# A change to a kernel

A Trainium2 kernel in raw Bass. Each change is traced through the code before it is run; then its result is given, and at the end why.

## The inputs

From the reference program:

~~~python
D_MODEL = 1024
BATCH = 1
SEQ = 512
DEPTH = 2
HEAD_DIM = 64
N_HEADS_A = 8
N_HEADS_B = 8
WIDTH_A = N_HEADS_A * HEAD_DIM
WIDTH_B = N_HEADS_B * HEAD_DIM
DILATED_CONFIGS = ((128, 1), (512, 4), (2048, 16))
SEG = 128
Q_BLOCK = 128
RET_HEADS = 4
RET_QK_DIM = D_MODEL // RET_HEADS
RET_V_DIM = 2 * D_MODEL // RET_HEADS
RET_CHUNK = 128
MLP_HIDDEN = 4 * D_MODEL
RMS_EPS = 1e-6
GN_EPS = 1e-6
EVEN_IN = 3 * WIDTH_A + 3 * WIDTH_B + N_HEADS_B
ODD_IN = 6 * D_MODEL
N_EVEN = (DEPTH + 1) // 2
N_ODD = DEPTH // 2
kernel_name = "hybrid_dilated_fox_retention_trunk"
_drawn_inputs = setup_inputs
def setup_inputs(seed: int = 0) -> dict:
    key = jax.random.key(seed)
    ks = jax.random.split(key, 12)
    f32 = jnp.float32
    out_scale = (2.0 * DEPTH) ** -0.5
    def dense(k, shape, fan_in, scale=1.0):
        return jax.random.normal(k, shape, f32) * (scale * fan_in ** -0.5)
    return {
        "x": jax.random.normal(ks[0], (BATCH, SEQ, D_MODEL), f32),
        "norm_mix_g": 1.0 + 0.02 * jax.random.normal(ks[1], (DEPTH, D_MODEL), f32),
        "norm_ffn_g": 1.0 + 0.02 * jax.random.normal(ks[2], (DEPTH, D_MODEL), f32),
        "even_w_in": dense(ks[3], (N_EVEN, D_MODEL, EVEN_IN), D_MODEL),
        "even_b_f": 2.0 + 0.5 * jax.random.normal(ks[4], (N_EVEN, N_HEADS_B), f32),
        "even_w_out": dense(ks[5], (N_EVEN, WIDTH_A + WIDTH_B, D_MODEL), WIDTH_A + WIDTH_B, out_scale),
        "odd_w_in": dense(ks[6], (N_ODD, D_MODEL, ODD_IN), D_MODEL),
        "odd_w_out": dense(ks[7], (N_ODD, 2 * D_MODEL, D_MODEL), 2 * D_MODEL, out_scale),
        "ffn_w_in": dense(ks[8], (DEPTH, D_MODEL, MLP_HIDDEN), D_MODEL),
        "ffn_w_out": dense(ks[9], (DEPTH, MLP_HIDDEN, D_MODEL), MLP_HIDDEN, out_scale),
        "final_g": 1.0 + 0.02 * jax.random.normal(ks[10], (D_MODEL,), f32),
    }
def setup_inputs(seed=0):
    import zlib
    import numpy as np
    out = dict(_drawn_inputs(seed))
    spreads = {}
    factors = {'norm_mix_g': 3.677, 'norm_ffn_g': 3.289, 'final_g': 2.927}
    for name, (base, spread) in spreads.items():
        noise = np.random.default_rng([zlib.crc32(name.encode()), seed]).standard_normal(out[name].shape)
        drawn = base * np.exp(spread * noise) if base else spread * noise
        out[name] = jnp.asarray(drawn.astype(out[name].dtype))
    for name, factor in factors.items():
        out[name] = (out[name] * factor).astype(out[name].dtype)
    return out
~~~

## The kernel

This version passes the check below. Parts that the changes do not touch are left out, as marked.

~~~python
from contextlib import ExitStack
import numpy as np
import concourse.bass as bass
from concourse import mybir
F32 = mybir.dt.float32
F32R = mybir.dt.float32r
BF16 = mybir.dt.bfloat16
F16 = mybir.dt.float16
ALU = mybir.AluOpType
ACT = mybir.ActivationFunctionType
P = 128
S = 512
D = 1024
TT = S // P
KT = D // P
HD = 64
# ... lines 17 to 34 left out
PRODUCTS = ((0, True, (-1, 6), (-1, 2), (1, 0), False),
# ... lines 36 to 48 left out
SECTION = {section: n for n, section in enumerate(SECTIONS)}
# ... lines 50 to 59 left out
USE = {key: n for n, key in enumerate(USES)}
PRODUCT_KEYS = [(*section, v) for section in SECTIONS if section != ("qk", 0)
                for v in (QK_VALUES if section[0] == "qk" else values_of(*section))]
PRODUCT_COUNT = {key: n for n, key in enumerate(PRODUCT_KEYS)}
SUM_COUNT = {(section, v): 16 * n + 16 for v in (T1, T2, T3, T4)
             for n, section in enumerate(x for x in SECTIONS if x != ("qk", 0) and (x != ("qk", 2) or v in (T3, T4)))}
TILES = {}
for _n, _section in enumerate(SECTIONS):
# ... lines 68 to 77 left out
def load_tile(key):
    return TILES[key[:2]][loads_of(*key[:2]).index(key[2])]
# ... lines 80 to 84 left out
        _loads[load_tile(_key)] += 2 if _section[0] == "qk" else 1
# ... lines 86 to 114 left out
def split_count(kind, n, part, half):
    if kind == "qk" and n:
        i = QK_VALUES.index(part)
# ... lines 118 to 121 left out
    return TILES["qk", n][tile], slice(256 * cols, 256 * cols + 256)
# ... lines 123 to 130 left out
def out_added(p, i, t=1):
    return 14 * p + OUT_ADDS[p].index((i, t)) + 1
# ... lines 133 to 138 left out
E_PANELS = [("v", 0), ("qk", 0), ("qk", 1), ("qk", 2), ("v", 1), ("qk", 3), ("out", 0), ("out", 1)]
# ... lines 140 to 145 left out
def e_job_of(pair, which):
    panel = {0: 1, 1: 2, 2: 3, 3: 5}[pair // 2]
    return e_first_job(panel) + 2 * (pair % 2) + which
def e_lev(job):
    return e_aev(job) - (4 if job < e_first_job(4) else 8)
def e_aev(job):
    return job + 1 if job < GATE_JOB else job
STEPS = {7: [(0, None, None, None)],
         8: [(1, 0, None, None)],
         9: [(2, 1, 0, None)],
         10: [(3, 2, 1, None)],
         11: [(4, 3, 2, 0)],
         12: [(5, 4, 3, None)],
         13: [(6, 5, 4, 1)],
         14: [(7, 6, 5, None)],
         15: [(8, 7, 6, 2)],
         16: [(9, 8, 7, None)],
         17: [(10, 9, None, 3)],
         18: [(11, 10, None, None)],
         21: [(None, None, 8, None)],
         22: [(12, 11, 9, None)],
         23: [(13, 12, 10, 4)],
         24: [(14, 13, 11, None), (15, 14, 12, 5)]}
# ... lines 169 to 175 stand in the diff
UNITS = ((3,), (2,), (1, 0))
ORDER = (3, 2, 1, 0)
# ... lines 178 to 184 stand in the diff
    return h - 1 if h < 8 else h - 2
def early_split(j):
    return j - 1 in STEPS and STEPS[j - 1][0][0] is not None and j < LAST_KEY
def landed_count(h):
    return OWN.index(h) + 1 if h in OWN else h + 1 - sum(own < h for own in OWN)
def value_count(j):
    return j if j < 4 else j - 13
def out_bank(j):
    return {27: 2, 28: 3}.get(j, j % 2)
def value_order(h):
    return (3, 2, 1, 0) if h % 2 else (0, 1, 2, 3)
def trunk(nc, x_in, norm_mix_g, norm_ffn_g, even_w_in, even_b_f, even_w_out, odd_w_in, odd_w_out,
          ffn_w_in, ffn_w_out, final_g, c_ident, c_causal, c_delta, c_lncount, c_decay, out, negc_dram):
    gains = [norm_mix_g[0:1, :], norm_ffn_g[0:1, :], norm_mix_g[1:2, :], norm_ffn_g[1:2, :],
             final_g.rearrange("(a d) -> a d", a=1)]
    x_tiles = x_in.rearrange("b (t p) d -> (b t) p d", p=P)
    out_tiles = out.rearrange("b (t p) d -> (b t) p d", p=P)
    w_even = even_w_in[0]
    w_eout = even_w_out[0]
    w_odd = odd_w_in[0]
    w_oout = odd_w_out[0]
    with ExitStack() as ctx:
        def sb(name, shape, dt=F32):
            return ctx.enter_context(nc.sbuf_tensor(name, shape, dt))
        def sem(name):
            return ctx.enter_context(nc.semaphore(name))
# ... lines 211 to 258 left out
        k_stack = arena_q[:, 2048:4096].rearrange("p (s h n) -> p s h n", s=2, h=2)
        k_lo = [part.rearrange("p (h n) -> p h n", h=2) for part in (x_q[:, 3 * D:4 * D], gain_q[:, :])]
        ROWS = (slice(0, HD), slice(HD, P))
# ... lines 262 to 308 left out
        def residual_part(i, t):
            rows, cols = PRODUCTS[i][4]
            return x[:, 2 * rows + t, 512 * cols:512 * cols + 512]
        def out_part_of(i, t):
            rows, cols = PRODUCTS[i][4]
            return x[:, 2 * (1 - rows) + t, 512 * cols:512 * cols + 512]
# ... lines 315 to 334 left out
        decay = (arena[:, 2048:2560], gain[:, 0:512])
        y_even = arena[:, 2048:4096].rearrange("p (k n) -> p k n", k=4)
        y_odd = arena[:, 8192:10240].rearrange("p (k n) -> p k n", k=4)
        third_tmp = arena[:, 0:1024].rearrange("p (k n) -> p k n", k=4)
        out_ring = [[arena_q[:, o:o + 1024].rearrange("p (k n) -> p k n", k=4) for o in parts]
                    for parts in ((5120, 7168), (4096, 6144), (0, 1024))]
        rv_parts = [arena_q[:, o:o + 2048].rearrange("p (t n) -> p t n", t=TT) for o in (4096, 6144)]
        rv_f = arena[:, 6144:8192].rearrange("p (t n) -> p t n", t=TT)
        ATT_OFF = (0, 512, 896, 1152)
        QK_BANK = (2, 3, 0, 1)
        oT = [arena_r[:, 0:8, :], arena_r[:, 8:16, :]]
        bank = [ctx.enter_context(nc.psum_tensor(f"bank{i}", [P, 512], F32)) for i in range(5)]
        pv = ctx.enter_context(nc.psum_tensor("pv", [P, 1024], F32))
        bank += [pv[:, 0:512], pv[:, 512:1024], ctx.enter_context(nc.psum_tensor("bank7", [P, 512], F32))]
        def parts_of(h):
            if h in OWN:
                return parts_own[OWN.index(h)]
            return parts_f if h >= 8 and h % 2 == 0 else parts_r
# ... lines 353 to 359 stand in the diff
            o = UNIT_AT[u] + P * UNIT_BLOCKS[u]
            return parts_of(h)[:, o:o + P * UNIT_BLOCKS[u]]
        raw_landed = [sem(f"raw_landed{c}") for c in range(4)]
        hi_split = sem("hi_split")
        lo_split = sem("lo_split")
        job_done = sem("job_done")
        aev = sem("aev")
        lev = sem("lev")
        last_key = sem("last_key")
        dev = sem("dev")
        x_landed = [sem(f"x_landed{t}") for t in range(TT)]
        ident_landed = sem("ident_landed")
        const_landed = sem("const_landed")
        wf_landed = sem("wf_landed")
        gain_landed = sem("gain_landed")
        first_gain = sem("first_gain")
        decay_landed = [sem(f"decay_landed{n}") for n in range(2)]
        mask_made = sem("mask_made")
# ... lines 378 to 396 left out
        var_ready = sem("var_ready")
        rstd_ready = sem("rstd_ready")
        xn_ready = sem("xn_ready")
        xnT_done = sem("xnT_done")
        hT_hi = sem("hT_hi")
        hT_lo = sem("hT_lo")
        gate_low = sem("gate_low")
        gate_abs = sem("gate_abs")
        gate_min = sem("gate_min")
        gate_exp = sem("gate_exp")
        gate_ln = sem("gate_ln")
        negc_ready = sem("negc_ready")
        negc_saved = sem("negc_saved")
        table_tmp = sem("table_tmp")
        table_ready = sem("table_ready")
        bias_landed = [sem(f"bias_landed{i}") for i in range(2)]
        score_done = sem("score_done")
        logit_ready = sem("logit_ready")
# ... lines 415 to 423 stand in the diff
        o_summed = sem("o_summed")
        pv_done = sem("pv_done")
        rden_ready = sem("rden_ready")
        o_norm = sem("o_norm")
        oT_done = sem("oT_done")
        oT_hi = sem("oT_hi")
        oT_lo = sem("oT_lo")
        m_landed = [sem(f"m_landed{i}") for i in range(8)]
        m_hi = sem("m_hi")
        m_lo = sem("m_lo")
        t_made = {v: [sem(f"t_made_{v}_{half}") for half in range(2)] for v in (T1, T2, T3, T4)}
        h_copied = sem("h_copied")
        hs_hi = sem("hs_hi")
        hs_lo = sem("hs_lo")
        h_summed = sem("h_summed")
        part_copied = [sem(f"part_copied{n}") for n in range(3)]
        m_relu = sem("m_relu")
        last_relu = sem("last_relu")
# ... lines 442 to 482 left out
        def _(sp):
            def load_x(t):
                sp.dma_start(x[:, t, :], x_tiles[t]).then_inc(x_landed[t], 16)
            def quarter(n, c, srcs):
                if n == 0:
                    pass
                else:
                    sp.wait_ge(lo_split, 4 * n + c - 3)
                for e, src in enumerate(srcs):
                    dst = raw[:, c, e, :]
                    if len(src.shape) == 3:
                        dst = dst.rearrange("p (w n) -> p w n", w=2)
                    sp.dma_start(dst, src).then_inc(raw_landed[c], 16)
# ... lines 496 to 500 left out
            def panel(n, srcs):
                for c in range(4):
                    quarter(n, c, srcs[2 * c:2 * c + 2])
            def e_panel(n):
                kind, i = E_PANELS[n]
                if kind == "v":
                    return plain(w_even, 0, 3 * WA * i + 2 * WA)
                if kind == "qk":
                    return query_key(w_even, 3 * WA * (i // 2) + 256 * (i % 2), WA)
                return plain(w_eout, 0, 512 * i)
            load_x(0)
            first = e_panel(0)
            quarter(0, 0, first[0:2])
            quarter(0, 1, first[2:4])
            load_x(1)
            for c in range(2, 4):
                quarter(0, c, first[2 * c:2 * c + 2])
            load_x(2)
            load_x(3)
            with nc.allow_non_contiguous_dma(reason="eight biases, one a partition"):
                for dst, src in ((causal[:, :], c_causal), (delta, c_delta), (lncount, c_lncount),
                                 (bias_f[:, :], even_b_f.rearrange("a f -> f a"))):
                    sp.dma_start(dst, src).then_inc(const_landed, 16)
# ... lines 524 to 541 stand in the diff
                        turn_parts(0)
                    if v is not None and v + 1 < NHEAD:
                        turn_parts(v + 1)
            panel(1, e_panel(1))
            panel(2, e_panel(2))
# ... lines 547 to 557 stand in the diff
            def split_done(key, half):
                sp.wait_ge(m_lo, split_count(*key, half))
            def added_by(section, values, half):
                for value in values:
                    sp.wait_ge(t_made[value][half], SUM_COUNT[section, value])
            def tile_free(key, half):
                kind, n, part = key
                if (kind, n) == ("mlp", 0):
                    tile = load_tile(key)
                    if tile < 2:
                        sp.wait_ge(lo_split, 4 * (PAN_O - 1) + 2 * tile + half + 1)
                    else:
                        sp.wait_ge(job_done, JOB_O - 4)
                    return
                before = SECTIONS[SECTION[kind, n] - 1]
                if before[0] == "qk" and before[1] and part in ("B12", B22):
                    added_by(before, (T4,), half)
                    split_done((*before, T3 if part == "B12" else T4), half)
                elif before[0] == "qk":
# ... lines 577 to 586 left out
            def block_in(key):
# ... lines 588 to 590 left out
                for half in range(2):
                    tile_free(key, half)
                    dst = raws[tile][:, 1024 * half:1024 * half + 1024].rearrange("p (k n) -> p k n", k=2)
                    if kind == "qk":
                        r0 = 512 * k + 256 * half
                        for kk in range(2):
                            src = w_odd[r0 + P * kk:r0 + P * kk + P, 0:2 * D].rearrange("p (w n) -> p w n", w=2)
                            sp.dma_start(dst[:, kk].rearrange("p (w n) -> p w n", w=2),
# ... lines 599 to 609 left out
                    sp.dma_start(dst, src).then_inc(m_landed[2 * tile + half], 16)
# ... lines 611 to 613 left out
            for t in range(2):
                sp.wait_ge(xn_ready, 16 + 2 * t + 1)
                sp.dma_start(out_tiles[token_tile(4, t)], xn_end[:, t, :]).then_inc(out_saved[t], 16)
            sp.wait_ge(tile_scaled, 1)
            sp.dma_start(out_tiles[token_tile(4, 2)][:, 512:D], xn_last[:, 0, 512:D]).then_inc(out_saved[0], 16)
            sp.wait_ge(first_done, 1)
            sp.dma_start(out_tiles[token_tile(4, 2)][:, 0:512], xn_last[:, 0, 0:512]).then_inc(out_saved[0], 16)
            sp.wait_ge(first_done, 2)
            sp.dma_start(out_tiles[token_tile(4, TT - 1)][:, 0:512], xn_last[:, 1, 0:512]).then_inc(out_saved[1], 16)
            sp.wait_ge(out_saved[0], 16 * 3)
            sp.wait_ge(out_saved[1], 16 * 3)
        @block.tensor
        def _(pe):
# ... lines 627 to 642 left out
            def first_stage(g, i):
# ... lines 644 to 647 left out
                if g % CHUNKS == 0:
                    if op in (S1, S4, S2, S3):
                        pe.wait_ge(hs_lo, 4 * (norm - 1) + (S1, S4, S2, S3).index(op) + 1)
                    else:
                        pe.wait_ge(hT_lo, ht_count(norm, *{A11: (1, 0), A12: (1, 1), A22: (3, 1)}[op]))
                for b in range(2):
# ... lines 654 to 681 left out
                    for m in range(2):
# ... lines 683 to 686 left out
                        for k in range(4):
# ... lines 688 to 691 left out
                            for n, (p, q) in enumerate(PASSES):
# ... lines 693 to 698 left out
            def second_stage(g, i, t, turned=None):
# ... lines 700 to 711 left out
                for k in range(4):
# ... lines 713 to 721 left out
                    for n, (a, b) in enumerate(PASSES):
# ... lines 723 to 725 left out
                if (g, i, t) == (2 * CHUNKS - 1, 6, 1):
                    pe.wait_ge(last_relu, 2 * g + 2)
                    for f, cols in enumerate((LOW, HIGH)):
                        for k in range(4):
                            for n, (a, b) in enumerate(PASSES):
# ... lines 731 to 746 left out
                for _ in range(count):
                    pe.matmul(bank[1][:, :], zeros[:, 0:P], zeros, start=True, stop=True)
            pe.wait_ge(zeros_made, 1)
            keep_busy(WARM_UP)
            pe.wait_ge(ident_landed, 16)
            pe.wait_ge(first_gain, 16)
            pe.transpose(bank[0][:, 0:KT], gain_rows, ident[0:KT, 0:KT]).then_inc(gain_turned, 1)
            keep_busy(2)
            pe.wait_ge(gain_col, 1)
            for k in range(KT):
                mm = pe.transpose(bank[2 + k // 4][:, P * (k % 4):P * (k % 4) + P],
                                  gain_cols[:, k:k + 1].to_broadcast([P, P]), ident[:, :])
                if k % 4 == 3:
                    mm.then_inc(gain_spread, 1)
            keep_busy(3)
            def scores_unit(h, u):
                q = 3 * h + u
                ready = ((4 * h - 1), 4 * h, 4 * h + 1)[u]
                if ready > 0:
# ... lines 766 to 773 stand in the diff
                if h == 0 and u == 0:
                    pe.wait_ge(k_zeros, 4)
                for tb in UNITS[u]:
                    n = P * (tb + 1)
                    tokens = slice(P * tb, P * tb + P)
                    pe.matmul(dst[:, col:col + n], q_stack[:, st, head, tokens], k_stack[:, st, head, 0:n],
                              start=True, stop=False)
                    mm = pe.matmul(dst[:, col:col + n], q_stack[:, st, head, tokens], k_lo[st][:, head, 0:n],
                                   start=False, stop=True)
                    col += n
                mm.then_inc(score_done, 1)
            def gather_values(h):
                if h:
                    pe.wait_ge(o_summed, h)
                pe.wait_ge(value_last, 4 if h < 8 else 8)
                for u in range(3):
                    pe.wait_ge(*landed(h, u))
                    block = UNIT_AT[u]
                    for tb in UNITS[u]:
                        for s in range(tb + 1):
                            hi = turned_of(h)[:, block:block + P]
                            lo = turned_of(h)[:, block + P * UNIT_BLOCKS[u]:block + P * UNIT_BLOCKS[u] + P]
# ... lines 796 to 808 left out
            def out_part(j, ks):
                n = 6 + (j - e_first_job(6)) // 4
                w, t = (n + 1) % 2, (j - e_first_job(6)) % 4
                for k in ks:
# ... lines 813 to 816 left out
                    for i, (a, b) in enumerate(PASSES):
# ... lines 818 to 821 left out
            def e_job_free(j):
# ... lines 823 to 829 left out
                elif p < 25:
                    pe.wait_ge(lev, e_lev(p) + (p == LAST_KEY))
# ... lines 832 to 864 left out
            def project(j, k, stat, mov):
                if k == 0:
                    e_job_free(j)
                for i, (a, b) in enumerate(PASSES):
# ... lines 869 to 881 left out
            mm.then_inc(job_done, 1)
            def k_tile(j, k):
                n = (j - 1) // 4
                q, w = j - e_first_job(n), (n + 1) % 2
                if n >= 6:
                    if k == 0 and j < 27:
                        e_job_free(j)
                    if k == 0 and j >= 27:
                        pe.wait_ge(logit_ready, 4 * NHEAD - (2 if j == 27 else 0))
                    out_part(j, [k])
                    return
                if q == 0 and k % 2 == 0:
                    pe.wait_ge(lo_split, 4 * n + k // 2 + 1)
                if E_PANELS[n][0] == "v":
                    project(j, k, lambda k, a: hT[a][:, k, P * q:P * q + P], lambda k, b: panel_part(w, b, k))
                else:
                    c = 256 * (q % 2) + P * (q // 2)
                    project(j, k, lambda k, a: panel_part(w, a, k)[:, c:c + P], lambda k, b: hT[b][:, k, :])
# ... lines 900 to 907 stand in the diff
                pieces = 10 * len(steps)
                for i, (j, k) in enumerate(jobs_k):
                    k_tile(j, k)
                    for n in range(i * pieces // len(jobs_k), (i + 1) * pieces // len(jobs_k)):
                        attention(*steps[n // 10], n % 10)
            for j in range(GATE_JOB + 1, 25):
                beside(STEPS.get(j - 1, []), [(j, k) for k in range(KT)])
            last = STEPS[24]
            beside(last[0:1], [(25, 0), (25, 1), (25, 2), (25, 3)])
            beside(last[1:2], [(25, 4), (26, 0), (26, 1), (26, 2), (26, 3)])
            beside(TAIL[0:1], [(26, 4), (25, 5), (26, 5), (27, 0), (27, 1), (27, 2)])
            beside(TAIL[1:2], [(27, 3), (27, 4), (27, 5), (28, 0), (28, 1), (28, 2)])
            beside(TAIL[2:3], [(28, 3), (28, 4)])
            beside(TAIL[3:4], [(28, 5)])
            for j in range(25, 29):
                out_part(j, range(EARLY_KT, KT))
            for j in range(29, 33):
                e_job_free(j)
# ... lines 926 to 933 left out
            def qk_part(h, q, part, tokens, waits):
                use = USE["qk", h, part]
                first = QK_BANK[q]
                for k in range(4):
                    if waits:
                        w_ready(use, k)
                    for i, (a, b) in enumerate(PASSES):
                        stat = w_slots[use_slot(use)][:, a, k, P * q:P * q + P]
                        if tokens is None:
# ... lines 943 to 968 left out
            def r_qk(h):
                for i, (op, value, to) in enumerate(QK_ORDER):
                    use = USE["qk", h, i // 2]
                    for m in range(2):
# ... lines 973 to 996 left out
                        for k in range(4):
                            for n, (p, q) in enumerate(PASSES):
# ... lines 999 to 1002 left out
            def r_scores(h):
                for s in range(4):
# ... lines 1005 to 1009 left out
                    for k in range(2):
                        for i, (a, b) in enumerate(PASSES):
# ... lines 1012 to 1015 left out
            def value_gate(h, i, tiles=range(2)):
# ... lines 1017 to 1019 left out
                if h == 0 and op in (S1, S4, S2, S3):
                    pe.wait_ge(hs_lo, 4 + (S1, S4, S2, S3).index(op) + 1)
                for b in tiles:
# ... lines 1023 to 1040 left out
                    for k in range(4):
                        if b == 0:
                            w_ready(use, k)
                        for n, (p, q) in enumerate(PASSES):
# ... lines 1045 to 1049 left out
            def r_values(h, t):
# ... lines 1051 to 1053 left out
                for s in range(t + 1):
                    pe.wait_ge(v_lo, 4 * h + s + 1)
                    o = ATT_OFF[s] + P * (t - s)
                    for i, (a, b) in enumerate(PASSES):
# ... lines 1058 to 1072 left out
            TURNS = {(0, 0, 0): 3, (0, 0, 6): 2, (0, 1, 3): 1, (1, 0, 2): 0}
            def out_product(p, i, t):
# ... lines 1075 to 1087 left out
                for m, (k, n) in enumerate(order):
                    if (i, t, m) in TURNS:
                        turn_tile(h, TURNS[i, t, m])
# ... lines 1091 to 1134 left out
        def _(act):
            def split(n, c, slot, first_job=None):
                if first_job is not None:
                    act.wait_ge(job_done, first_job)
                act.wait_ge(raw_landed[c], 32 * n + 32)
                nc.scalar.activation(panel_quarter(slot, 0, c), raw[:, c], ACT.Copy).then_inc(hi_split, 1)
# ... lines 1141 to 1208 left out
            def h_sum_hi(norm, op):
                act.wait_ge(s_made, sums_of(norm) + (S1, S2, S4, S3).index(op) + 1)
# ... lines 1211 to 1227 left out
            def qk_value_hi(n, value):
                i = QK_VALUES.index(value)
                use, (tile, cols) = USE["qk", n, i // 2], qk_source(n, value)
# ... lines 1231 to 1239 left out
                        act.wait_ge(m_landed[2 * tile + half], LANDED["qk", n, QK_LOAD[value]])
# ... lines 1241 to 1276 left out
            def operand_hi(g, i):
# ... lines 1278 to 1284 left out
                else:
                    act.wait_ge(s_made, sums_of(2 * (g // CHUNKS) + 1) + 4 * (g % CHUNKS + 1) + (S1, S2, S4, S3).index(op) + 1)
# ... lines 1287 to 1394 left out
            split(0, 0, 1)
            split(0, 1, 1)
            hT_parts(0, 0, (0,))
            square_sum(0, 1)
            split(0, 2, 1)
            hT_parts(0, 0, (1,))
            split(0, 3, 1)
# ... lines 1402 to 1410 left out
            def exps(h, tbs):
                for tb in tbs:
                    c = ORDER.index(tb)
# ... lines 1414 to 1422 left out
            def parts_hi(g, u):
                act.wait_ge(prob_ready, 4 * g + (1, 2, 4)[u])
                if same_parts_before(g) is not None:
                    act.wait_ge(*landed(same_parts_before(g), u))
                o, n = OFF[UNITS[u][0]], P * UNIT_BLOCKS[u]
                nc.scalar.activation(hi_of(g, u), prob[:, g % 2, o:o + n], ACT.Copy, scale=P_SCALE).then_inc(p_hi, 1)
            def step(h, g, v, pair, next_split=None):
                for u in range(3):
                    if g is not None:
                        parts_hi(g, u)
                if h is not None:
                    exps(h, UNITS[0])
                if next_split is not None:
                    split_for(next_split)
                if h is not None:
                    exps(h, UNITS[1])
                if pair is not None:
                    output_hi(pair)
                if h is not None:
                    exps(h, UNITS[2])
            def split_for(j):
                n = (j - 1) // 4 if j > GATE_JOB else 0
                q = j - e_first_job(n)
                split(n + 1, q, n % 2, e_first_job(n) if q == 0 else None)
# ... lines 1447 to 1451 left out
            for n, (kind, i) in enumerate(E_PANELS):
                for q in range(4):
                    j = e_first_job(n) + q
                    if j == LAST_KEY or early_split(j):
                        pass
                    elif n < 7:
                        split_for(j)
                    elif q < 2:
                        w_hi(0, 0, q)
                    if kind == "v" and q or n in (1, 5) and q == 0:
                        value_second(3 if n == 1 else j - 1)
                    if kind == "v":
                        act.wait_ge(job_done, j + 1)
                        if i == 0:
                            act.wait_ge(xn_ready, min(q + 1, 3))
                        if i == 1:
                            act.wait_ge(pv_done, 8)
                        nc.scalar.activation(v_parts[:, q, :, HD:2 * HD], bank[e_bank(j)][:, :].rearrange("p (h n) -> p h n", h=NFOX),
                                             ACT.Copy).then_inc(aev, 1)
                    if kind == "qk":
                        pair, which = 2 * i + q // 2, q % 2
                        act.wait_ge(job_done, j + 1)
                        if pair >= 2:
                            act.wait_ge(score_done, 6 * (pair - 1))
                        st, src = pair % 2, bank[j % 2]
                        for head, own in enumerate(ROWS):
                            if which == 0:
# ... lines 1479 to 1493 stand in the diff
                                         ).then_inc(gate_low, 1)
                    act.wait_ge(gate_abs, 1)
                    nc.scalar.activation(gate[:, 2, :], gate[:, 1, :], ACT.Exp, scale=-1.0).then_inc(gate_exp, 1)
                    act.wait_ge(gate_exp, 1)
                    nc.scalar.activation(gate[:, 1, :], gate[:, 2, :], ACT.Ln, bias=1.0).then_inc(gate_ln, 1)
                if n == 5:
                    for st in TAIL:
                        step(*st)
            norm_tiles(1)
            for g in range(CHUNKS):
                mlp(g)
            def qk_copy(h, n):
                sums, value = QK_SUMS[h], (B11, T1, T2)[n]
                if n == 1:
                    act.wait_ge(p_done, product_done(("qk", h, value)))
                    nc.scalar.activation(qf[:, 1, :, HIGH], bank[sums["Y"]][:, :].rearrange("p (k n) -> p k n", k=2),
                                         ACT.Copy).then_inc(qk_copied[1], 1)
                    return
# ... lines 1512 to 1535 left out
            def r_scale(h, t):
                n = value_order(h).index(t)
# ... lines 1538 to 1549 left out
            def out_operand_hi(p, i):
# ... lines 1551 to 1561 left out
                else:
                    act.wait_ge(os_made, 4 * p + (S1, S2, S4, S3).index(op) + 1)
# ... lines 1564 to 1589 left out
            def r_head(h):
                vg = [("vg", h, v) for _, v in FIRST]
                if h == 0:
                    h_sum_hi(2, S1)
                    use_hi_both(vg[0])
                    for q, op in enumerate((S4, S2, S3)):
# ... lines 1596 to 1693 left out
        def _(dve):
            def split(n, c, slot):
                dve.wait_ge(hi_split, 4 * n + c + 1)
                nc.vector.tensor_tensor(panel_quarter(slot, 1, c), raw[:, c], panel_quarter(slot, 0, c).bitcast(F32),
                                        ALU.subtract).then_inc(lo_split, 1)
# ... lines 1699 to 1702 left out
            def normed(norm, t, half=None):
# ... lines 1704 to 1708 left out
                c = slice(0, D) if half is None else slice(512 * half, 512 * half + 512)
# ... lines 1710 to 1745 left out
            def last_variance(part):
# ... lines 1747 to 1756 left out
                own = ssum[:, 1:2] if part == 1 else ssum[:, TT - 1:TT]
                dst, done = (ssum[:, 0:1], sum_joined) if part == 1 else (var[:, TT - 1:TT], var_ready)
                nc.vector.scalar_tensor_tensor(out=dst, in0=own, scalar=1.0 / D, in1=ssum[:, 0:1],
# ... lines 1760 to 1810 left out
            split(0, 0, 1)
# ... lines 1812 to 1814 left out
            split(0, 1, 1)
# ... lines 1816 to 1818 left out
            split(0, 2, 1)
            split(0, 3, 1)
# ... lines 1821 to 1829 left out
            def logits(h, u):
# ... lines 1831 to 1835 left out
                if h >= 2:
                    dve.wait_ge(p_lo, 3 * (h - 2) + u + 1)
                dve.wait_ge(score_done, 3 * h + u + 1)
                col = 0
                for tb in UNITS[u]:
                    n = P * (tb + 1)
                    c = ORDER.index(tb)
# ... lines 1843 to 1852 left out
            def parts_lo(g, u):
                dve.wait_ge(p_hi, 3 * g + u + 1)
                o, n = OFF[UNITS[u][0]], P * UNIT_BLOCKS[u]
                nc.vector.scalar_tensor_tensor(out=lo_of(g, u), in0=prob[:, g % 2, o:o + n], scalar=P_SCALE, in1=hi_of(g, u),
                                               op0=ALU.mult, op1=ALU.subtract).then_inc(p_lo, 1)
# ... lines 1858 to 1871 left out
                    nc.vector.reciprocal(rden[:, pair % 2, :], den[:, pair % 2, :]).then_inc(rden_ready, 1)
                elif h == NHEAD - 1:
                    dve.wait_ge(rden_ready, pair + 1)
                    dve.wait_ge(o_summed, h + 1)
                    heads = o_sb[pair % 2].rearrange("p (k n) -> p k n", k=8)
                    nc.vector.tensor_tensor(heads, heads, rden[:, pair % 2, :].rearrange("p (k o) -> p k o", o=1).to_broadcast([P, 8, HD]),
                                            ALU.mult).then_inc(o_norm, 1)
            def output_lo(pair):
                dve.wait_ge(oT_hi, pair + 1)
                nc.vector.scalar_tensor_tensor(out=oT[1][:, pair, :], in0=bank[7][:, :], scalar=P_SCALE ** -1,
                                               in1=oT[0][:, pair, :].bitcast(F32), op0=ALU.mult,
                                               op1=ALU.subtract).then_inc(oT_lo, 1)
            def key_lo(j, head):
                st, src = (2 * E_PANELS[5][1] + (j - e_first_job(5)) // 2) % 2, bank[j % 2]
                own = ROWS[head]
                done = nc.vector.tensor_tensor(k_lo[st][own, head, :], src[own, :], k_stack[own, st, head, :].bitcast(F32),
                                               ALU.subtract)
                done.then_inc(lev, 1)
# ... lines 1890 to 1895 stand in the diff
                if v is not None:
                    value_sum(v)
                if h is not None:
                    logits(h, 1)
                    logits(h, 2)
                if pair is not None:
                    output_lo(pair)
            def value_rest_of(j):
                c = value_count(j)
                dve.wait_ge(aev, e_aev(j))
                if c == 4:
                    dve.wait_ge(oT_done, 3)
                elif c:
                    dve.wait_ge(value_last, c)
                nc.vector.tensor_tensor(v_rest[c // 4].rearrange("p (h n) -> p h n", h=NFOX),
                                        bank[e_bank(j)][:, :].rearrange("p (h n) -> p h n", h=NFOX),
                                        v_parts[:, c % 4, :, HD:2 * HD], ALU.subtract).then_inc(value_rest, 1)
            for n, (kind, i) in enumerate(E_PANELS):
                for q in range(4):
                    j = e_first_job(n) + q
# ... lines 1916 to 1923 stand in the diff
                    if kind != "out" and n + 1 not in POOL_PANELS:
                        split(n + 1, q, n % 2)
                    if kind == "v":
                        value_rest_of(j)
                    if kind == "qk":
                        pair, which = 2 * i + q // 2, q % 2
                        dve.wait_ge(aev, e_aev(j))
                        st, src = pair % 2, bank[j % 2]
                        for head, own in enumerate(ROWS):
                            if which == 0:
                                last = nc.vector.scalar_tensor_tensor(
                                    out=q_stack[ROWS[1 - head], st, head, :], in0=src[own, :], scalar=HD ** -0.5,
                                    in1=q_stack[own, st, head, :].bitcast(F32), op0=ALU.mult, op1=ALU.subtract)
                            else:
                                last = nc.vector.tensor_tensor(k_lo[st][own, head, :], src[own, :],
                                                               k_stack[own, st, head, :].bitcast(F32), ALU.subtract)
                        last.then_inc(lev, 1)
                    if kind == "out":
# ... lines 1942 to 1944 left out
                        if n < 7:
                            if q == 0:
                                dve.wait_ge(lo_split, 4 * 7)
                            split(n + 1, q, n % 2)
# ... lines 1949 to 1996 left out
            def h_sum_lo(norm, op):
                dve.wait_ge(hs_hi, 4 * (norm - 1) + (S1, S4, S2, S3).index(op) + 1)
# ... lines 1999 to 2167 left out
            def qk_value_lo(n, value):
                i = QK_VALUES.index(value)
                use, (tile, cols) = USE["qk", n, i // 2], qk_source(n, value)
# ... lines 2171 to 2490 left out
        def _(pool):
# ... lines 2492 to 2508 left out
            for n, (st, head) in enumerate(((0, 0), (0, 1), (1, 0), (1, 1))):
                nc.gpsimd.memset(k_lo[st][ROWS[1 - head], head, :].bitcast(F32), 0.0).then_inc(k_zeros, 1)
# ... lines 2511 to 2527 left out
            def split_lo(n, c):
                pool.wait_ge(hi_split, 4 * n + c + 1)
                pool.wait_ge(lo_split, 4 * n + c)
                nc.gpsimd.tensor_tensor(panel_quarter((n + 1) % 2, 1, c), raw[:, c],
                                        panel_quarter((n + 1) % 2, 0, c).bitcast(F32), ALU.subtract).then_inc(lo_split, 1)
            def mask(h, tb, dst=None):
                own = table[:, h % 2, P * tb:P * tb + P]
                nc.gpsimd.tensor_tensor(own if dst is None else dst, own, causal[:, :], ALU.add).then_inc(mask_made, 1)
            def first_masks(h):
                pool.wait_ge(bias_landed[h % 2], 16 * ((h - 8) // 2 + 1))
                mask(h, TT - 1)
                pool.wait_ge(logit_ready, 4 * h)
                mask(h, 0, first_block[:, :])
            def later_masks(h):
                pool.wait_ge(logit_ready, 4 * h + 1)
                mask(h, 2)
                pool.wait_ge(logit_ready, 4 * h + 2)
                mask(h, 1)
            def normalise(pair):
                pool.wait_ge(rden_ready, pair + 1)
                pool.wait_ge(o_summed, 2 * (pair + 1))
                heads = o_sb[pair % 2].rearrange("p (k n) -> p k n", k=8)
                nc.gpsimd.tensor_tensor(heads, heads, rden[:, pair % 2, :].rearrange("p (k o) -> p k o", o=1).to_broadcast([P, 8, HD]),
                                        ALU.mult).then_inc(o_norm, 1)
            for c in range(4):
# ... lines 2553 to 2587 stand in the diff
            split_lo(5, 0)
            normalise(3)
            first_masks(10)
            bias_table(11)
            later_masks(10)
            split_lo(5, 1)
            value_third(4)
            first_masks(11)
            bias_table(12)
            later_masks(11)
            split_lo(5, 2)
            value_third(5)
            bias_table(13)
            first_masks(12)
            split_lo(5, 3)
            value_third(6)
            split_lo(6, 0)
            value_third(7)
            split_lo(6, 1)
            later_masks(12)
            split_lo(6, 2)
            first_masks(13)
            bias_table(14)
            normalise(4)
# ... lines 2612 to 2622 stand in the diff
            def add_tile(value, half, dst, src):
                part = slice(1024 * half, 1024 * half + 1024)
                pool.dma_start(raws[dst][:, part], raws[src][:, part], accum_op=ALU.add).then_inc(t_made[value][half], 16)
            def add_columns(n, value, half, dst, src):
                (to, to_cols), (of, of_cols) = qk_source(n, dst), qk_source(n, src)
                k = slice(2 * half, 2 * half + 2)
                to, of = (raws[tile].rearrange("p (k n) -> p k n", k=4)[:, k, cols] for tile, cols in ((to, to_cols), (of, of_cols)))
                pool.dma_start(to, of, accum_op=ALU.add).then_inc(t_made[value][half], 16)
            def qk_weight_sum(n, value):
                for half in range(2):
                    if value == T1:
                        pool.wait_ge(m_landed[2 * qk_source(n, "B12")[0] + half], LANDED["qk", n, 0])
                        pool.wait_ge(m_lo, split_count("qk", n, B11, half))
                        add_columns(n, T1, half, B11, "B12")
                    elif value == T3:
                        pool.wait_ge(m_landed[2 * qk_source(n, B22)[0] + half], LANDED["qk", n, 1])
                        if n == 2:
                            pool.wait_ge(qk_made, half + 1)
                        else:
# ... lines 2642 to 2692 left out
            def gn_inv_std(h):
                for n, t in enumerate(value_order(h)):
# ... lines 2695 to 2754 left out
~~~

## The check

Each version is built for the chip and then run in the instruction-level simulator with its race detector on. The run must end, and the outputs must be finite and agree with the reference within bounds. A version can fail by a data race, a semaphore race, a deadlock, NaN or inf, wrong values, a read of memory that it has not written, or a refusal by the build. The simulator fills memory that was never written with NaN and refuses most reads of bytes that still belong to an earlier tile.

## Change 1, to the kernel above

~~~diff
--- before.py
+++ after.py
@@ -169,7 +169,6 @@
 LAST_KEY = 24
 TAIL = [(None, 15, 13, None), (None, None, 14, 6), (None, None, 15, None), (None, None, None, 7)]
 OWN = (13, 15)
-COPIED_PAIRS = 6
 EARLY_KT = 6
 WARM_UP = 9
 P_SCALE = 2.0 ** 14
@@ -178,7 +177,9 @@
 OFF = {3: 0, 2: 512, 1: 896, 0: 1152}
 UNIT_BLOCKS = (4, 3, 3)
 UNIT_AT = (0, 8 * P, 14 * P)
-POOL_PANELS = range(2, 7)
+POOL_PANELS = range(5, 7)
+TURNS = ((0,), (1, 2))
+TURN_OF = {u: d for d, units in enumerate(TURNS) for u in units}
 def same_parts_before(h):
     if h == 0 or h == 8 or h in OWN:
         return None
@@ -353,7 +354,7 @@
         def turned_of(h):
             return turned_own[OWN.index(h)] if h in OWN else turned_main
         def landed(h, u):
-            return (p_own if h in OWN else p_landed)[u], 16 * landed_count(h)
+            return (p_own if h in OWN else p_landed)[TURN_OF[u]], 16 * landed_count(h)
         def hi_of(h, u):
             return parts_of(h)[:, UNIT_AT[u]:UNIT_AT[u] + P * UNIT_BLOCKS[u]]
         def lo_of(h, u):
@@ -415,9 +416,8 @@
         prob_ready = sem("prob_ready")
         p_hi = sem("p_hi")
         p_lo = sem("p_lo")
-        p_landed = [sem(f"p_landed{u}") for u in range(3)]
-        p_own = [sem(f"p_own{u}") for u in range(3)]
-        key_copied = sem("key_copied")
+        p_landed = [sem(f"p_landed{d}") for d in range(len(TURNS))]
+        p_own = [sem(f"p_own{d}") for d in range(len(TURNS))]
         value_rest = sem("value_rest")
         value_mid = sem("value_mid")
         value_last = sem("value_last")
@@ -524,18 +524,13 @@
             sp.dma_start(wf[:, :, :], w_even[:, 6 * WA:6 * WA + NFOX].rearrange("(k p) n -> p k n", p=P)
                          ).then_inc(wf_landed, 16)
             def turn_parts(h):
-                for u in range(3):
-                    sp.wait_ge(p_lo, 3 * h + u + 1)
-                    if u == 0 and h:
+                for units in TURNS:
+                    sp.wait_ge(p_lo, 3 * h + units[-1] + 1)
+                    if units[0] == 0 and h:
                         sp.wait_ge(pv_done, {13: 12, 14: 13, 15: 14}.get(h, h))
-                    o, n = UNIT_AT[u], 2 * UNIT_BLOCKS[u]
+                    o, n = UNIT_AT[units[0]], 2 * sum(UNIT_BLOCKS[u] for u in units)
                     sp.dma_start_transpose(turned_of(h)[:, o:o + P * n].rearrange("p (k n) -> p k n", n=P),
-                                           parts_of(h)[:, o:o + P * n]).then_inc(landed(h, u)[0], 16)
-            def copy_keys(pair):
-                sp.wait_ge(aev, e_aev(e_job_of(pair, 1)))
-                for head, own in enumerate(ROWS):
-                    sp.dma_start(k_stack[ROWS[1 - head], pair % 2, head, :].bitcast(F32),
-                                 k_stack[own, pair % 2, head, :].bitcast(F32)).then_inc(key_copied, 16)
+                                           parts_of(h)[:, o:o + P * n]).then_inc(landed(h, units[0])[0], 16)
             def turn_next(steps):
                 for h, g, v, _ in steps:
                     if (h, g) == (1, 0):
@@ -547,11 +542,11 @@
             for n in range(1, 6):
                 for q in range(4):
                     j = e_first_job(n) + q
-                    quarter(n + 2, q, e_panel(n + 2)[2 * q:2 * q + 2])
-                    if E_PANELS[n][0] == "qk" and q % 2 and 2 * E_PANELS[n][1] + q // 2 < COPIED_PAIRS:
-                        copy_keys(2 * E_PANELS[n][1] + q // 2)
+                    if j != LAST_KEY:
+                        quarter(n + 2, q, e_panel(n + 2)[2 * q:2 * q + 2])
                     turn_next(STEPS.get(j, []))
             turn_next(TAIL)
+            quarter(7, 3, e_panel(7)[6:8])
             sp.wait_ge(pv_done, NHEAD)
             for t in range(TT):
                 load_x(t)
@@ -766,8 +761,6 @@
                     pe.wait_ge(logit_ready, ready)
                 if u == 0:
                     pe.wait_ge(lev, e_lev(e_job_of(h // 2, 1)) + (h == NHEAD - 1))
-                    if h // 2 < COPIED_PAIRS:
-                        pe.wait_ge(key_copied, 32 * (h // 2 + 1))
                 dst = bank[2 + q % 2]
                 col = 0
                 head, st = h % 2, (h // 2) % 2
@@ -900,8 +893,9 @@
             def attention(h, g, v, pair, n):
                 if n == (0 if h == 14 else 1) and v is not None:
                     gather_values(v)
-                if n in (0, 3, 6) and h is not None:
-                    scores_unit(h, n // 3)
+                at = (4, 6, 8) if h == 12 else (0, 3, 6)
+                if n in at and h is not None:
+                    scores_unit(h, at.index(n))
                 if n == 5 and pair is not None:
                     turn_output(pair)
             def beside(steps, jobs_k):
@@ -1479,15 +1473,15 @@
                                 last = nc.scalar.activation(q_stack[own, st, head, :], src[own, :], ACT.Copy,
                                                             scale=HD ** -0.5)
                             else:
-                                for rows in ROWS if pair >= COPIED_PAIRS else (own,):
+                                for rows in ROWS:
                                     last = nc.scalar.activation(k_stack[rows, st, head, :], src[own, :], ACT.Copy)
                                 if j == LAST_KEY and head == 0:
                                     last.then_inc(last_key, 1)
                         last.then_inc(aev, 1)
-                        if j == LAST_KEY:
-                            split(n + 1, q, n % 2)
                     for st in STEPS.get(j, []):
                         step(*st, j + 1 if early_split(j + 1) else None)
+                    if j == LAST_KEY:
+                        split_for(j)
                 if n == 0:
                     act.wait_ge(job_done, GATE_JOB + 1)
                     nc.scalar.activation(gate[:, 2, :], bank[GATE_JOB % 2][32:GATE_COLS, :], ACT.Copy
@@ -1890,6 +1884,9 @@
             def step(h, g, v, pair):
                 if h is not None:
                     logits(h, 0)
+                if h == 14:
+                    dve.wait_ge(aev, e_aev(LAST_KEY))
+                    key_lo(LAST_KEY, 1)
                 if g is not None:
                     for u in range(3):
                         parts_lo(g, u)
@@ -1916,8 +1913,6 @@
                     if j == LAST_KEY:
                         dve.wait_ge(last_key, 1)
                         key_lo(j, 0)
-                        dve.wait_ge(aev, e_aev(j))
-                        key_lo(j, 1)
                         for st in STEPS[j]:
                             step(*st)
                         continue
@@ -2553,35 +2548,23 @@
                 value_third(c)
             pool.wait_ge(const_landed, 16 * 4)
             bias_table(0)
-            split_lo(2, 0)
             bias_table(1)
             pool.wait_ge(negc_ready, 1)
             pool.dma_start(negc_dram, negc).then_inc(negc_saved, 16)
-            split_lo(2, 1)
-            split_lo(2, 2)
-            split_lo(2, 3)
             bias_table(2)
-            split_lo(3, 0)
             bias_table(3)
-            split_lo(3, 1)
             bias_table(4)
-            split_lo(3, 2)
             normalise(0)
             bias_table(5)
-            split_lo(3, 3)
             bias_table(6)
-            split_lo(4, 0)
             normalise(1)
             bias_table(7)
-            split_lo(4, 1)
             pool.wait_ge(negc_saved, 16)
             bias_table(8)
-            split_lo(4, 2)
             normalise(2)
             first_masks(8)
             bias_table(9)
             later_masks(8)
-            split_lo(4, 3)
             first_masks(9)
             bias_table(10)
             later_masks(9)
@@ -2612,11 +2595,11 @@
             later_masks(13)
             first_masks(14)
             bias_table(15)
-            split_lo(6, 3)
             later_masks(14)
             normalise(5)
             first_masks(15)
             later_masks(15)
+            split_lo(6, 3)
             normalise(6)
             pool.wait_ge(score_done, 3 * NHEAD)
             load_gain(1)
~~~

### Trace

1. Hunks in order.
   - Constants: `COPIED_PAIRS` goes. `POOL_PANELS` becomes `range(5, 7)`. `TURNS` and `TURN_OF` are new.
   - `landed` indexes by `TURN_OF[u]`. `p_landed` and `p_own` have two semaphores each. `key_copied` goes.
   - SP: `turn_parts` issues two transposes instead of three, `copy_keys` goes, and `quarter(7, 3)` moves behind `turn_next(TAIL)`.
   - PE: the `key_copied` wait goes. Head 12 scores at pieces 4, 6, 8.
   - ACT: both row halves of `k_stack` are written for every pair. The LAST_KEY split moves behind the steps.
   - DVE: `key_lo(LAST_KEY, 1)` moves into the step of head 14. Splits of panels 2 to 4 arrive through `POOL_PANELS`.
   - Pool: twelve `split_lo` calls go, and `split_lo(6, 3)` moves behind `later_masks(15)`.

2. Name clash: the tensor block has its own `TURNS = {(0, 0, 0): 3, ...}`. That assignment is local to the tensor `_`. The semaphore lists are built in `trunk`, and `turn_parts` is in the SP function, so both see the module tuple. PE's `gather_values` goes through `landed`, which uses `TURN_OF`. No clash.

3. Transpose ranges. `UNIT_AT` is (0, 8P, 14P) and `UNIT_BLOCKS` is (4, 3, 3). Turn (0,) covers o = 0, n = 8, so columns 0 to 8P. Turn (1, 2) covers o = 8P, n = 12, so 8P to 20P, which is unit 1 (8P to 14P) and unit 2 (14P to 20P) with no gap. Its wait is `p_lo >= 3 * h + 3`, and `parts_lo` on DVE follows `p_hi` of the same unit, so all hi and lo bytes exist.

4. Landing counts: each head adds 16 once to each of two semaphores, and `landed_count(h)` counts heads. For h = 0 the target is 16, for h = 12 it is 208, for 14 it is 224, and for 13 and 15 it is 16 and 32 on `p_own`. Can two transposes share a semaphore in flight? `turn_parts(h)` waits `pv_done`; `gather_values` of the previous user of that destination waited both landings. For 14 the wait is 13, hence head 12 gathered; for 15 it is 14, hence 13 gathered. No overlap. All transposes stay on the SP stream, so the two-stream corruption that the Trainium skill's DMA page warns of does not arise.

5. ACT's `parts_hi(g, 1)` now waits for units 1 and 2 of the earlier user of the buffer. For g = 1 that is head 0, turned by SP at STEPS[8]; its `p_lo` 3 comes from DVE's step at 8, which needs nothing from ACT's step 9. For g = 14 it is head 12, turned at STEPS[24][0] (v = 11), needing `p_lo` 39 from STEPS[23] and `pv_done` 12 from PE's piece 0 of head 14. No cycle.

6. Panels 2 to 4 on DVE. At job j = 5, DVE runs `split(2, 0, 1)`, waiting `hi_split >= 9`. ACT's `split_for(5)` waits `job_done >= 5` and raw data that `panel(2, ...)` loaded after `lo_split` 5. At j = 9, `split(3, 0, 0)` waits `hi_split` 13; ACT gives it inside `step` of STEPS[8]. At j = 16, `split(4, 3, 1)` waits 20; SP loaded that quarter at j = 12 after `lo_split` 16, which DVE gave at j = 12. Each supplier is earlier than its consumer. The lo slot is free because the hi split waited `job_done` before it.

7. `lo_split` ordering: 1 to 20 now come from DVE in its queue order. `split_lo(5, 0)` waits `lo_split >= 20`; each later Pool split waits its predecessor; DVE's panel 7 waits `lo_split, 4 * 7`. No two incrementers overlap.

8. Does Pool lose an ordering it relied on? `split_lo(2, 0)` to `(4, 3)` only waited on ACT's splits and the previous lo split. Between them stood `bias_table` and `normalise`. `normalise(0)` has its own waits (`rden_ready` 1, `o_summed` 2). The body of `bias_table` is left out; yet hi split (2, 3) comes beside head 0's step and never implied that head 0's logits had finished with the table, so those removed waits could not have guarded its reuse. Queue order of the remaining calls: `normalise(1)` needs `o_summed` 4 (STEPS[12]), and `bias_table(7)` is needed at STEPS[14]. `normalise(2)` needs 6 (STEPS[14]); `first_masks(8)` needs `logit_ready` 32 (STEPS[14]). Nothing runs backwards.

9. Key rows. For every pair ACT writes `k_stack[rows, st, head, :]` from `src[own, :]` for both `rows`, and `aev` rides on the very last write. DVE waits `aev`, then increments `lev`, and PE's `scores_unit` waits `lev`. So the rows formerly filled by DMA are ordered through `lev`. The overwrite for pair 2 waits `score_done` 6, heads 0 and 1; for pair 7 it waits 36, heads up to 11. Both halves have all their readers finished. The written values equal the copied ones, since both take the same rounding of the same PSUM data.

10. LAST_KEY. `last_key` is incremented on the second row write of head 0, so `key_lo(24, 0)` and score 14 (`lev >= 16`) see both halves. In DVE `step(14, 13, 11, None)`, `logits(14, 0)` needs score 14, which needs only `lev` 16. Then `aev >= 24` comes from ACT before its steps, and `key_lo(24, 1)` brings `lev` to 17. Head 15 waits 17. Question: can PE reuse bank 0 early? Job 26 waits `e_lev(p) + (p == LAST_KEY)` = 17, so the read of bank 0 is finished. Job 25 uses bank 1. Could PE stall on 26 before score 14? Scores 14 sit beside (25, 0) to (25, 3), before (26, 0). No cycle.

11. Late split (6, 3). ACT's `split_for(24)` gives n = 5, q = 3, `split(6, 3, 1, None)`, the same arguments as the removed line. It comes after the steps of heads 14 and 15. Those need Pool's masks 14 and 15 and `normalise(5)`, all placed before `split_lo(6, 3)`. `normalise(6)` comes after it and is used in TAIL[1], after ACT's split. PE's wait in `out_part` is left out; but before the TAIL ends it uses k up to 5 only (`EARLY_KT = 6`), which is quarter 2, `lo_split` 27, from `split_lo(6, 2)`.

12. SP's `quarter(7, 3)` waits `lo_split >= 28`. Had it stayed at j = 24 it would stand before turns 12 to 15, which heads 14 and 15 depend on. After TAIL it waits only on ACT's and Pool's late split. ACT's `split_for(28)` then gets `raw_landed[3]` = 256. Closed.

13. Head 12 pieces 4, 6, 8: the index is below 10, so all three units run. `gather_values(9)` at piece 1 now precedes score 12. It needs `o_summed` 9 (STEPS[21]), `value_last` 8 (`value_third(7)`, before `later_masks(12)`) and head 9's turn (SP at STEPS[21]). None depends on head 12's later logits. SP's `quarter(7, 2)` at j = 23 waits for Pool behind `later_masks(12)`, and DVE's logits 12 need only earlier SP work. Closed.

14. Every relocated wait has an earlier supplier. The riskiest new access is `key_lo(24, 1)` reading bank 0 late, closed by `e_lev(p) + (p == LAST_KEY)`; next is the late split, closed by `EARLY_KT`. The forecast is that the version passes, with the hidden `out_part` and `bias_table` lines as the remaining doubt.

Verdict before the run: it passes the check (chance of passing: 86 in 100).

### Result

The version passed the check. It also gave the right result on a Trainium2 chip.

## Why change 1 passed

A near version deadlocked:

~~~text
DeadlockException: Deadlock detected!
simulate(): machine quiescent with 45 timeline(s) still parked — deadlock:
  core 0 I-12477: parked on SemWait { wait: SyncWait { sync_type: semaphore, id: 162, ant_name: Some("p_hi"), wait_mode: sem_ge_imm, wait_value: Some(43), wait_reg: None }, receive_overhead_ns: 7 }
  core 0 I-14837: parked on SemWait { wait: SyncWait { sync_type: semaphore, id: 160, ant_name: Some("logit_ready"), wait_mode: sem_ge_imm, wait_value: Some(62), wait_reg: None }, receive_overhead_ns: 35 }
[cut]
~~~

From that version to this one:

~~~diff
--- before.py
+++ after.py
@@ -543,7 +543,9 @@
                 for q in range(4):
                     j = e_first_job(n) + q
-                    quarter(n + 2, q, e_panel(n + 2)[2 * q:2 * q + 2])
+                    if j != LAST_KEY:
+                        quarter(n + 2, q, e_panel(n + 2)[2 * q:2 * q + 2])
                     turn_next(STEPS.get(j, []))
             turn_next(TAIL)
+            quarter(7, 3, e_panel(7)[6:8])
             sp.wait_ge(pv_done, NHEAD)
             for t in range(TT):
~~~

The place most easily broken is SP's load of the last panel-7 quarter. `quarter(7, 3)` waits `lo_split` for 4 * 7 + 3 - 3 = 28. That increment is Pool's `split_lo(6, 3)`, which this change puts behind `later_masks(15)`, whose last wait is `logit_ready` 4 * 15 + 2 = 62.

DVE gives 62 with `logits(15, 1)`. In its `step` that call follows `parts_lo(14, 0)`, which waits `p_hi` 3 * 14 + 0 + 1 = 43. ACT gives 43 in `parts_hi(14, 0)` only after head 12's turn has landed (`landed(same_parts_before(g), u)`). SP issues that turn in `turn_next(STEPS[24])`.

The near version issued `quarter(7, 3)` at j = 24, before that `turn_next`. SP then waited for Pool, Pool for DVE, DVE for ACT, and ACT for SP. The message prints the two middle waits, `p_hi` 43 and `logit_ready` 62. The rest is cut, so the SP and ACT links are likely, read from the code.

`if j != LAST_KEY` and `quarter(7, 3, e_panel(7)[6:8])` after `turn_next(TAIL)` open the ring. The rule comes from the code: a queue must not wait for something that depends on its own later instructions. Before the change `split_lo(6, 3)` stood ahead of `later_masks(14)`, so the early load did not close this ring.

The trace in hindsight. The forecast was right. Step 12 decided it: it placed `quarter(7, 3)` at `lo_split >= 28` and said that at j = 24 it "would stand before turns 12 to 15", which is the near version's ring. Step 11 supplied the other half, Pool's late `split_lo(6, 3)`; step 5 supplied head 12's turn.



Step 8 rested partly on the left-out body of `bias_table`, and step 11 on the left-out wait in `out_part`. The pass settles both for the simulator, and the chip run gave the right result. Step 14 ranked the late read of bank 0 as the riskiest access; no run shows a version that breaks there.

To carry over. When a split is moved later on one engine's queue, find every load on another queue that waits for its count, and check that no instruction behind that load is needed to reach the split. Here the load had to move behind the turns as well.
